# A change to a kernel

A Trainium2 kernel in Tile. Each change is traced through the code before it is run; then its result is given, and at the end why.

## The inputs

From the reference program:

~~~python
D_MODEL = 1024
BATCH = 1
SEQ = 256
DEPTH = 2
HEAD_DIM = 64
D_MIX = D_MODEL
N_HEADS_TOTAL = D_MIX // HEAD_DIM
N_HEADS_DIL = N_HEADS_TOTAL // 2
N_LRU_BLOCKS = N_HEADS_TOTAL // 4
N_HEADS_SB = N_HEADS_TOTAL // 4
W_DIL = N_HEADS_DIL * HEAD_DIM
W_LRU = N_LRU_BLOCKS * HEAD_DIM
W_SB = N_HEADS_SB * HEAD_DIM
D_IN = 4 * W_DIL + 2 * W_LRU + 4 * W_SB
ROPE_DIM = HEAD_DIM // 4
ROPE_THETA = 500000.0
DILATED_PATTERNS = ((128, 1), (512, 4), (2048, 16))
CONV_WIDTH = 4
LRU_C = 8.0
Q_BLOCK = 128
EPS = 1e-6
kernel_name = 'hybrid_dilated_rglru_stickbreaking'
_drawn_inputs = setup_inputs
def setup_inputs(seed: int = 0) -> dict:
    key = jax.random.key(seed)
    ks = jax.random.split(key, 13)
    f32 = jnp.float32
    x = jax.random.normal(ks[0], (BATCH, SEQ, D_MODEL), f32)
    norm_gain = 1.0 + 0.02 * jax.random.normal(ks[1], (DEPTH, D_MODEL), f32)
    w_in = jax.random.normal(ks[2], (DEPTH, D_MODEL, D_IN), f32) * D_MODEL ** -0.5
    conv_w = jax.random.normal(ks[3], (DEPTH, CONV_WIDTH, W_LRU), f32) * CONV_WIDTH ** -0.5
    conv_b = 0.01 * jax.random.normal(ks[4], (DEPTH, W_LRU), f32)
    gate_a_w = jax.random.normal(ks[5], (DEPTH, N_LRU_BLOCKS, HEAD_DIM, HEAD_DIM), f32) * HEAD_DIM ** -0.5
    gate_a_b = 0.01 * jax.random.normal(ks[6], (DEPTH, N_LRU_BLOCKS, HEAD_DIM), f32)
    gate_x_w = jax.random.normal(ks[7], (DEPTH, N_LRU_BLOCKS, HEAD_DIM, HEAD_DIM), f32) * HEAD_DIM ** -0.5
    gate_x_b = 0.01 * jax.random.normal(ks[8], (DEPTH, N_LRU_BLOCKS, HEAD_DIM), f32)
    u = jax.random.uniform(ks[9], (DEPTH, W_LRU), f32, minval=0.9, maxval=0.999)
    a0 = u ** (1.0 / LRU_C)
    lru_lambda = jnp.log(a0) - jnp.log1p(-a0)
    w_out = jax.random.normal(ks[10], (DEPTH, D_MIX, D_MODEL), f32) * D_MIX ** -0.5
    final_gain = 1.0 + 0.02 * jax.random.normal(ks[11], (D_MODEL,), f32)
    return {'x': x, 'norm_gain': norm_gain, 'w_in': w_in, 'conv_w': conv_w, 'conv_b': conv_b,
            'gate_a_w': gate_a_w, 'gate_a_b': gate_a_b, 'gate_x_w': gate_x_w, 'gate_x_b': gate_x_b,
            'lru_lambda': lru_lambda, 'w_out': w_out, 'final_gain': final_gain}
def setup_inputs(seed=0):
    import zlib
    import numpy as np
    out = dict(_drawn_inputs(seed))
    spreads = {}
    factors = {'norm_gain': 4.688,
     'conv_b': 3.54,
     'gate_a_b': 29.979,
     'gate_x_b': 26.581,
     'final_gain': 8.008}
    for name, (base, spread) in spreads.items():
        noise = np.random.default_rng([zlib.crc32(name.encode()), seed]).standard_normal(out[name].shape)
        drawn = base * np.exp(spread * noise) if base else spread * noise
        out[name] = __import__('jax').numpy.asarray(drawn.astype(out[name].dtype))
    for name, factor in factors.items():
        out[name] = (out[name] * factor).astype(out[name].dtype)
    return out
~~~

## The kernel

This version passes the check below.

~~~python
from contextlib import ExitStack
import numpy as np
import concourse.bass as bass
import concourse.tile as tile
from concourse import mybir
from concourse._compat import with_exitstack
F32 = mybir.dt.float32
F32R = mybir.dt.float32r
BF16 = mybir.dt.bfloat16
AF = mybir.ActivationFunctionType
ALU = mybir.AluOpType
P = 128
S = 256
D = 1024
L = 2
NT = S // P
NK = D // P
HD = 64
NHA = 8
NHC = 4
EPS = 1e-6
LRU_C = 8.0
BIG = 1e30
NCH = 18
AHEAD = 2
WST = 5
SCR = 7
LATE = 320
WARM = 7
C_DG = 0
C_ID = 127
C_NM = 256
C_W = 640
SM_P = 16
SM_W = 512
SHUF = list(range(8, 16)) + list(range(0, 8)) + list(range(16, 32))
CH_AV, CH_CV, CH_CQ, CH_CK, CH_BX, CH_CG, CH_BG, CH_AG, CH_O = 0, 2, 3, 4, 7, 10, 11, 12, 14
CH_AQ, CH_AK = (5, 8), (6, 9)
PAIRED = ((), (CH_CQ, CH_CK, CH_AQ[0], CH_AK[0], CH_BX, CH_AQ[1], CH_AK[1]))
@with_exitstack
def trunk_kernel(ctx: ExitStack, tc: tile.TileContext, x, first_x, first, wpack, prm_d, gatew, gains, consts, rope, out):
    nc = tc.nc
    act, dve, pe, gps = nc.scalar, nc.vector, nc.tensor, nc.gpsimd
    cst = ctx.enter_context(tc.tile_pool(name="cst", bufs=1))
    wst = ctx.enter_context(tc.tile_pool(name="wst", bufs=WST))
    wsp = ctx.enter_context(tc.tile_pool(name="wsp", bufs=4))
    sb = ctx.enter_context(tc.tile_pool(name="sb", bufs=1))
    wk = ctx.enter_context(tc.tile_pool(name="wk", bufs=2))
    pp = ctx.enter_context(tc.tile_pool(name="pp", bufs=3, space=bass.MemoryType.PSUM))
    at = ctx.enter_context(tc.tile_pool(name="at", bufs=4, space=bass.MemoryType.PSUM))
    yp = ctx.enter_context(tc.tile_pool(name="yp", bufs=1, space=bass.MemoryType.PSUM))
    def bank(pool, tag):
        return pool.tile([P, 512], F32, name=tag, tag=tag)
    def scr(w):
        return wk.tile([P, 512], F32, name="scr", tag="scr", bufs=SCR)[:, 0:w]
    nosync = mybir.DependencyInfo(mybir.DependencyClass.NoSync, mybir.DependencyReason.DATA)
    def dep(inst, on):
        tc.add_manual_dep(inst.ins, on.ins.name, nosync)
        return inst
    loaded = {"load": None, "users": []}
    def table(name, behind=()):
        load = act.preload_act_table_set(name)
        for u in (*loaded["users"], *behind):
            dep(load, u)
        loaded["load"], loaded["users"] = load, []
    def tab(*a, **k):
        i = dep(act.activation(*a, **k), loaded["load"])
        loaded["users"].append(i)
        return i
    def v2(a, n=2):
        return a.rearrange("p (b t) -> p b t", b=n)
    LN_EXP, SIGM = "natural_log_exp_and_others", "sigmoid_and_others"
    ctx.enter_context(tc.manual_schedule(engines={mybir.EngineType.PE}))
    def x_tile():
        xx = sb.tile([P, NK, 2, S], F32R, name="xx", tag="xx")
        return xx, xx[:, :, 0, :], xx[:, :, 1, :]
    xx, xh, xl = x_tile()
    split = {}
    def load_chunk(l, c):
        hi = wsp.tile([P, 2048], F32R, name="whi", tag="whi")
        lo = wsp.tile([P, 2048], F32R, name="wlo", tag="wlo")
        for i in range(2):
            st = wst.tile([P, 1024], F32, name="st", tag="st")
            nc.sync.dma_start(out=st, in_=wpack[l, c][:, i * 1024:(i + 1) * 1024])
            for j in range(0, 1024, 512):
                ws, ss = slice(i * 1024 + j, i * 1024 + j + 512), slice(j, j + 512)
                split[l, c] = act.activation(hi[:, ws], st[:, ss], AF.Copy)
                dve.tensor_sub(lo[:, ws], st[:, ss], hi[:, ws].bitcast(F32))
        return hi, lo
    order = [(l, c) for l in range(L) for c in range(NCH) if l > 0 or c > CH_CV]
    ready = {}
    pending = list(order)
    def ask(l, c, ahead=AHEAD):
        last = order.index((l, c)) + ahead
        while pending and order.index(pending[0]) <= last:
            i = pending.pop(0)
            ready[i] = load_chunk(*i)
    def weights(l, c, ahead=AHEAD):
        ask(l, c, ahead)
        return ready.pop((l, c))
    cold = sb.tile([P, 512], BF16, name="cold", tag="th")
    dve.memset(cold, 0.0)
    x0 = sb.tile([P, S + NK], F32, name="x0", tag="it")
    st0 = wst.tile([P, 1024], F32, name="st", tag="st")
    nc.sync.dma_start(out=x0, in_=first_x)
    act.dma_start(out=st0[:, S:S + 256], in_=first[0][:, S:S + 256])
    nc.sync.dma_start(out=st0[:, S + 256:S + 512], in_=first[0][:, S + 256:S + 512])
    act.dma_start(out=st0[:, S + 512:1024], in_=first[0][:, S + 512:1024])
    table(LN_EXP)
    av_ps = [bank(at, "s") for _ in range(NT)]
    cv_bk = [bank(pp, "pp") for _ in range(NT)]
    warm = bank(yp, "y")
    for i in range(WARM):
        pe.matmul(warm, cold[:, 0:P], cold, start=True, stop=True)
    pair = None
    for k in range(NK):
        st = st0 if k == 0 else wst.tile([P, 1024], F32, name="st", tag="st")
        if k > 0:
            nc.sync.dma_start(out=st, in_=first[k])
        x_in = x0 if k == 0 else st
        g = x0[:, S + k:S + k + 1]
        if k % 2 == 0:
            pair = [wsp.tile([P, 2048], F32R, name=n, tag=n) for n in ("whi", "wlo")]
        o = k % 2 * 768
        hi, lo = [a[:, o:o + 768] for a in pair]
        w = st[:, S:1024]
        act.activation(xh[:, k, :], x_in[:, 0:S], AF.Copy, scale=g)
        for c0, c1 in {0: ((0, 256), (256, 512)), 1: ((0, 512),)}.get(k, ()):
            dve.tensor_copy(hi[:, c0:c1], w[:, c0:c1])
        if k < 2:
            act.activation(hi[:, 512:768], w[:, 512:768], AF.Copy)
        else:
            act.activation(hi, w, AF.Copy)
        dve.scalar_tensor_tensor(xl[:, k, :], x_in[:, 0:S], g, xh[:, k, :].bitcast(F32), ALU.mult, ALU.subtract)
        for c0, c1 in ((0, 512), (512, 768)) if k < 2 else ((0, 768),):
            dve.tensor_sub(lo[:, c0:c1], w[:, c0:c1], hi[:, c0:c1].bitcast(F32))
        parts = ((av_ps, 0, 0, 256), (av_ps, 0, 256, 512)) if k == 0 else ((av_ps, 0, 0, 512),)
        parts += ((cv_bk, 512, 512, 768),)
        terms = tuple(enumerate(((xh, hi), (xl, hi), (xh, lo))))
        seq = [(i, p) for i in terms for p in parts] if k < 2 else [(i, p) for p in parts for i in terms]
        for (i, (a, b)), (ps, base, c0, c1) in seq:
            for t in range(NT):
                pe.matmul(ps[t][:, c0 - base:c1 - base], a[:, k, t * P:(t + 1) * P], b[:, c0:c1],
                          start=k == 0 and i == 0 and c0 == base, stop=k == NK - 1 and i == 2,
                          skip_group_check=True)
    prm_t = cst.tile([P, L * SM_P], F32, name="prm_t")
    nc.sync.dma_start(out=prm_t, in_=prm_d)
    ready[pending.pop(0)] = load_chunk(0, CH_CQ)
    xres = cst.tile([P, NT, D], F32, name="xres")
    for t in range(NT):
        nc.sync.dma_start(out=xres[:, t, :], in_=x[t * P:(t + 1) * P, :])
    con = cst.tile([P, C_W], F32, name="con")
    ident = con[:, C_ID:C_ID + P]
    nmask = con[:, C_NM:C_NM + 384]
    diag = con[:, C_DG:C_DG + 255]
    nc.sync.dma_start(out=con, in_=consts)
    tiny = cst.tile([P, 1], F32, name="tiny")
    dve.memset(tiny, 1e-19)
    ones = cst.tile([P, P], F32, name="ones")
    dve.memset(ones, 1.0)
    def rms_stats(t, eng):
        sq = wk.tile([P, 2], F32, name="sq", tag="sq", bufs=2)
        for i in range(2):
            act.activation(scr(512), xres[:, t, i * 512:(i + 1) * 512], AF.Square, accum_out=sq[:, i:i + 1])
        ss = wk.tile([P, 1], F32, name="ss", tag="ss", bufs=2)
        eng.tensor_scalar(ss, sq[:, 0:1], 1.0 / D, EPS, ALU.mult, ALU.add)
        ln = wk.tile([P, 1], F32, name="lnv", tag="lnv", bufs=2)
        tab(ln, sq[:, 1:2], AF.Ln, bias=ss, scale=1.0 / D)
        rstd = wk.tile([P, 1], F32, name="rstd", tag="rstd", bufs=4)
        tab(rstd, ln, AF.Exp, scale=-0.5)
        return rstd
    def split_psum(ps, hi, lo):
        act.activation(hi, ps, AF.Copy)
        dve.tensor_sub(lo, ps, hi.bitcast(F32))
    def mm3(ps, lhs, rhs, ks, first, last):
        lh, ll = lhs
        rh, rl = rhs
        seq = [(a, b, k) for a, b in ((lh, rh), (lh, rl), (ll, rh)) for k in ks]
        for i, (a, b, k) in enumerate(seq):
            pe.matmul(ps, a(k), b(k), start=first and i == 0, stop=last and i == len(seq) - 1)
    last = {}
    def finish(t, n2):
        ot = last["ot", t, n2] = scr(512)
        x_t = xres[:, t, n2 * 512:n2 * 512 + 512]
        if n2 == 0:
            sq = wk.tile([P, 3], F32, name="sq3", tag="sq3", bufs=2)
            last["sq", t] = sq, wk.tile([P, 1], F32, name="ss", tag="ss", bufs=2)
        sq, ss = last["sq", t]
        if n2 == 0:
            act.activation(scr(512), x_t, AF.Square, accum_out=sq[:, 0:1])
            gps.tensor_scalar(ss, sq[:, 0:1], 1.0 / D, EPS, ALU.mult, ALU.add)
            dve.tensor_mul(ot, x_t, last["gf"][:, 0:512])
            return
        c, late = 0, ss
        if t == 1:
            c, late = LATE, sq[:, 2:3]
            dve.tensor_tensor_reduce(scr(c), x_t[:, 0:c], x_t[:, 0:c], 1.0 / D, ss, ALU.mult, ALU.add, late)
        act.activation(scr(512 - c), x_t[:, c:512], AF.Square, scale=D ** -0.5, accum_out=sq[:, 1:2])
        dve.tensor_mul(ot, x_t, last["gf"][:, 512:1024])
        ln = wk.tile([P, 1], F32, name="lnv", tag="lnv", bufs=2)
        tab(ln, sq[:, 1:2], AF.Ln, bias=late)
        rstd = wk.tile([P, 1], F32, name="rstd", tag="rstd", bufs=4)
        tab(rstd, ln, AF.Exp, scale=-0.5)
        for half, queue in ((0, nc.sync), (1, act)):
            o = last["ot", t, half]
            if half == 0:
                dve.tensor_scalar(o, o, rstd, None, ALU.mult)
            else:
                act.activation(o, o, AF.Copy, scale=rstd)
            queue.dma_start(out=out[t * P:(t + 1) * P, half * 512:half * 512 + 512], in_=o)
    def normed(t):
        rstd = rms_stats(t, gps)
        xns = []
        for half in range(2):
            xn = scr(512)
            cs = slice(half * 512, half * 512 + 512)
            dve.scalar_tensor_tensor(xn, xres[:, t, cs], rstd, gn[:, cs], ALU.mult, ALU.mult)
            xns.append(xn)
        return xns
    def turn(xns, t, hi, lo):
        for half, xn in enumerate(xns):
            tp = bank(at, "s")
            for j in range(4):
                pe.transpose(tp[:, j * P:(j + 1) * P], xn[:, j * P:(j + 1) * P], ident)
            ks = slice(half * 4, half * 4 + 4)
            split_psum(tp.rearrange("p (k c) -> p k c", k=4),
                       hi[:, ks, t * P:(t + 1) * P], lo[:, ks, t * P:(t + 1) * P])
    c8 = cst.tile([P, L * 2], F32, name="c8")
    nc8 = cst.tile([P, L * 2], F32, name="nc8")
    def log_sigmoid_lambda():
        lam = prm_t.rearrange("p (q j) -> p q j", q=2 * L)[:, :, 7:8].rearrange("p b j -> p (b j)")
        def tn(name):
            return wk.tile([P, L * 2], F32, name=name, tag=name, bufs=1)
        lneg, labs, e, d2, sv, s2, acc, lmin = [tn(f"ls{i}") for i in range(8)]
        gps.tensor_scalar(lneg, lam, -1.0, None, ALU.mult)
        dve.tensor_tensor(labs, lam, lneg, ALU.max)
        tab(e, labs, AF.Exp, scale=-1.0)
        gps.tensor_scalar(d2, e, 2.0, None, ALU.add)
        dve.reciprocal(d2, d2)
        gps.tensor_mul(sv, e, d2)
        gps.tensor_mul(s2, sv, sv)
        n = 8
        gps.memset(acc, 2.0 / (2 * n + 1))
        for j in range(n - 1, -1, -1):
            gps.tensor_mul(acc, acc, s2)
            gps.tensor_scalar(acc, acc, 2.0 / (2 * j + 1), None, ALU.add)
        gps.tensor_mul(acc, acc, sv)
        dve.tensor_scalar(lmin, lam, 0.0, None, ALU.min)
        gps.tensor_sub(c8, lmin, acc)
        gps.tensor_scalar(c8, c8, LRU_C, None, ALU.mult)
        gps.tensor_scalar(nc8, c8, -1.0, None, ALU.mult)
    rp = cst.tile([P, 2, S], F32, name="rp")
    rp0 = cst.tile([P, 2, S], F32, name="rp0")
    rb = cst.tile([P, S], F32, name="rb")
    gn = cst.tile([P, D], F32, name="gn", tag="gn")
    for l in range(L):
        prm = prm_t[:, l * SM_P:(l + 1) * SM_P].rearrange("p (b j) -> p b j", b=2)
        if l > 0:
            xx, xh, xl = next_x
        ys = {}
        def y_half(h):
            ys[h] = [sb.tile([P, 4, S], F32R, name=n, tag=f"{n}{h}") for n in ("yh", "yl")]
        y_half(0)
        def proj_a(ps, w, t, kb, nk, cw, first, last):
            v = [a.rearrange("p (k c) -> p k c", c=cw) for a in w]
            ts_ = slice(t * P, t * P + P)
            mm3(ps, [lambda k, a=a: a[:, kb + k, ts_] for a in (xh, xl)],
                [lambda k, a=a: a[:, k, :] for a in v], range(nk), first, last)
        def proj_b(c, mid=None, to=None, sc=1.0):
            pair = c in PAIRED[l]
            hi, lo = [a.rearrange("p (k c) -> p k c", c=256) for a in weights(l, c, AHEAD - 1 if mid else AHEAD)]
            if pair:
                flat = None if to is not None else scr(512)
                to = v2(flat) if to is None else to
            else:
                flat = bank(pp, "pp")
            for b in range(2):
                cs = slice(b * P, b * P + P)
                if pair:
                    ps = bank(pp, "pp")
                    seq = [(0, k) for k in range(NK - 1)] + [(1, k) for k in range(NK)] + [(0, NK - 1)]
                    for i, (is_lo, k) in enumerate(seq):
                        if is_lo:
                            pe.matmul(ps[:, 0:S], lo[:, k, cs], xh[:, k, :], start=False, stop=False,
                                      skip_group_check=True)
                        else:
                            pe.matmul(ps, hi[:, k, cs], xx[:, k].rearrange("p h t -> p (h t)"), start=i == 0,
                                      stop=i == len(seq) - 1, skip_group_check=True)
                    low = wk.tile([P, S], F32, name="low", tag="low", bufs=2)
                    act.activation(low, ps[:, S:2 * S], AF.Copy, scale=sc)
                    if sc == 1.0:
                        dve.tensor_add(to[:, b, :], ps[:, 0:S], low)
                    else:
                        dve.scalar_tensor_tensor(to[:, b, :], ps[:, 0:S], sc, low, ALU.mult, ALU.add)
                else:
                    mm3(flat[:, b * 256:(b + 1) * 256], [lambda k, a=a: a[:, k, cs] for a in (hi, lo)],
                        [lambda k, a=a: a[:, k, :] for a in (xh, xl)], range(NK), True, True)
                if b == 0 and mid:
                    mid()
                    ask(l, c)
            return flat
        def proj_to(dst, c, mid=None, sc=1.0):
            if l > 0 and c in PAIRED[l]:
                proj_b(c, mid, dst, sc)
            else:
                scaled(dst, proj_b(c, mid), sc)
        def rows(ps, b=2):
            return v2(ps, b), rb.rearrange("p (o t) -> p o t", o=1).broadcast_to([P, b, S])
        if l > 0:
            xn1 = normed(1)
            av_w = [weights(l, CH_AV + i, 1 - i) for i in range(2)]
            cv_w = weights(l, CH_CV, 0)
            av_ps, cv_ps = [], bank(pp, "pp")
            for t in range(NT):
                av_ps.append(bank(at, "s"))
                for i in range(2):
                    proj_a(av_ps[t], av_w[i], t, 4 * i, 4, 512, i == 0, i == 1)
                if t == 0:
                    turn(xn1, 1, xh, xl)
                proj_a(cv_ps[:, t * 256:(t + 1) * 256], cv_w, t, 0, 8, 256, True, True)
            cv_bk = [cv_ps[:, t * 256:(t + 1) * 256] for t in range(NT)]
        if l == 0:
            rstd0 = [rms_stats(t, dve) for t in range(NT)]
        def rows_of_rstd():
            rb_ps = bank(yp, "y")
            for t in range(NT):
                dg = scr(P)
                dve.tensor_scalar(dg, ident, rstd0[t], None, ALU.mult)
                pe.matmul(rb_ps[:, t * P:(t + 1) * P], ones, dg, start=True, stop=True)
            dve.tensor_copy(rb, rb_ps[:, 0:S])
        va = sb.tile([P, NT, 512], F32, name="va", tag="va")
        vc = sb.tile([P, NT, 256], F32, name="vc", tag="vc")
        for t in range(NT):
            sc = rstd0[t] if l == 0 else 1.0
            act.activation(va[:, t, :], av_ps[t], AF.Copy, scale=sc)
            act.activation(vc[:, t, :], cv_bk[t][:, 0:256], AF.Copy, scale=sc)
        def scaled(dst, ps, sc=1.0):
            if l == 0:
                a, b = rows(ps)
                dve.scalar_tensor_tensor(dst, a, sc, b, ALU.mult, ALU.mult)
            else:
                act.activation(dst, v2(ps), AF.Copy, scale=sc)
        if l == 0:
            nc.sync.dma_start(out=rp, in_=rope)
        gw_t = sb.tile([P, SM_W], F32, name="gw_t", tag="gw_t")
        nc.sync.dma_start(out=gw_t, in_=gatew[:, l, :])
        gw = gw_t.rearrange("p (g b c) -> p g b c", g=2, b=2)
        def silu(dst, ps):
            sg = v2(scr(512))
            src = v2(ps)
            if l == 0:
                src = v2(scr(512))
                scaled(src, ps)
            tab(sg, src, AF.Sigmoid)
            dve.tensor_mul(dst, src, sg)
        def emit_y(src, gate, k0, n):
            dst = v2(scr(n * S), n)
            dve.tensor_mul(dst, src, gate)
            yh, yl = [v[:, k0 % 4:k0 % 4 + n, :] for v in ys[k0 // 4]]
            act.activation(yh, dst, AF.Copy)
            dve.tensor_sub(yl, dst, yh.bitcast(F32))
        def head(h):
            return slice((h % 2) * HD, (h % 2) * HD + HD), h // 2, slice(h * HD, (h + 1) * HD)
        def values(vt, wts, h0, y=None):
            y = bank(yp, "y") if y is None else y
            for p in (0, 2):
                for s0, o in ((0, 0), (1, 128)):
                    for i in (p, p + 1):
                        hr, _, hs = head(h0 + i)
                        pe.matmul(y[hr, p * 128 + o:p * 128 + 256], vt[:, s0, hs], wts[i][s0],
                                  start=s0 == 0, stop=s0 == 1)
            return v2(y)
        qc = sb.tile([P, 2, S], F32, name="qc", tag="q1")
        kc = sb.tile([P, 2, S], F32, name="kc", tag="k1")
        zs, sw = {}, {}
        halves = ((0, slice(0, 128)), (1, slice(128, 384)))
        def sb_scores():
            for p in (0, 2):
                for h in (p, p + 1):
                    zs[h] = bank(at, "s")
                for t, cs in halves:
                    for h in (p, p + 1):
                        hr, hb, _ = head(h)
                        pe.matmul(zs[h][:, cs], qc[hr, hb, t * P:(t + 1) * P], kc[hr, hb, 0:(t + 1) * P],
                                  start=t == 0, stop=True, skip_group_check=True)
            table(SIGM, [split[l, CH_AK[0]]])
            for h in range(NHC):
                z = zs[h][:, 0:384]
                bt, om = scr(384), scr(384)
                tab(om, z, AF.Sigmoid, scale=-1.0)
                tab(bt, z, AF.Sigmoid)
                w = sw[h] = wk.tile([P, 384], F32, name="sw", tag="sw", bufs=4)
                gps.memset(w[:, 127::256], 0.0)
                for lo, n in ((0, 127), (128, 255)):
                    dve.tensor_tensor_scan(w[:, lo:lo + n][:, ::-1], om[:, lo + 1:lo + 1 + n][:, ::-1],
                                           diag[:, 255 - n:255][:, ::-1], 0.0, ALU.mult, ALU.add)
                dve.tensor_mul(w, bt, w)
        def turned(tiles, h0, gs, to):
            for g in gs:
                tp = bank(at, "s")
                for i in range(4):
                    h, j = divmod(4 * g + i, 3)
                    pe.transpose(tp[:, i * P:(i + 1) * P], tiles[h0 + h][:, j * P:(j + 1) * P], ident)
                act.activation(to[g], tp, AF.Copy)
        def turned_tile():
            wv = wk.tile([P, 1536], F32, name="wv", tag="wv", bufs=1)
            return [wv[:, i:i + 512] for i in range(0, 1536, 512)], by_head(wv[:, 0:1024], wv[:, 1024:1536])
        def by_head(a, b):
            first = [a[:, 0:384], a[:, 384:768], None, b[:, 128:512]]
            parts = [h if h is None else (h[:, 0:256], h[:, 256:384]) for h in first]
            parts[2] = a[:, 768:1024], b[:, 0:128]
            return parts
        def rotate(ps, tiles, h0, tag):
            dst = tiles[h0] = sb.tile([P, 2, S], F32, name=tag, tag=tag)
            rt_ = rp0 if l == 0 else rp
            cc, ss = [rt_[:, i:i + 1, :].broadcast_to([P, 2, S]) for i in range(2)]
            sw = scr(512)
            dve.stream_shuffle(sw, ps, SHUF)
            dve.tensor_mul(dst, v2(ps), cc)
            dve.tensor_mul(v2(sw), v2(sw), ss)
            dve.tensor_add(dst, dst, v2(sw))
        qT, kT = {}, {}
        prob = {}
        def dil_scores(h0):
            sps = {}
            for p in (h0, h0 + 2):
                for h in (p, p + 1):
                    sps[h] = bank(at, "s")
                for t, cs in halves:
                    for h in (p, p + 1):
                        hr, hb, _ = head(h - h0)
                        pe.matmul(sps[h][:, cs], qT[h0][hr, hb, t * P:(t + 1) * P], kT[h0][hr, hb, 0:(t + 1) * P],
                                  start=True, stop=True)
            shifted = {}
            for h in range(h0, h0 + 4):
                xs = scr(384)
                mn = wk.tile([P, 2], F32, name="mn", tag="mn", bufs=4)
                for t, cs in halves:
                    dve.tensor_tensor_reduce(xs[:, cs], sps[h][:, cs], nmask[:, cs], -0.125, 3e38,
                                             ALU.add, ALU.min, mn[:, t:t + 1])
                shifted[h] = xs, mn
            return shifted
        def dil_softmax(shifted):
            for h, (xs, mn) in shifted.items():
                pr = wk.tile([P, 384], F32, name="pr", tag="pr", bufs=4)
                den = wk.tile([P, 2], F32, name="den", tag="den", bufs=4)
                for t, cs in halves:
                    tab(pr[:, cs], xs[:, cs], AF.Exp, bias=mn[:, t:t + 1], scale=-1.0, accum_out=den[:, t:t + 1])
                dve.reciprocal(den, den)
                for t, cs in halves:
                    dve.tensor_scalar(pr[:, cs], pr[:, cs], den[:, t:t + 1], None, ALU.mult)
                prob[h] = pr
        def dil_transposes(h0):
            if h0 == 0:
                a = sb.tile([P, 1024], F32, name="pa", tag="yh1")
                b = sb.tile([P, 512], F32, name="pb", tag="yl1")
                to, heads = (a[:, 0:512], a[:, 512:1024], b), by_head(a, b)
            else:
                to, heads = turned_tile()
            turned(prob, h0, range(3), to)
            return heads
        bxp = sb.tile([P, 2, 259], F32, name="bxp", tag="bxp")
        xc = sb.tile([P, 2, S], F32, name="xc", tag="xc")
        xs = sb.tile([P, 2, S], F32, name="xs", tag="xs")
        rt = sb.tile([P, 2, S], F32, name="rt", tag="rt")
        it = sb.tile([P, 2, S], F32, name="it", tag="it")
        th = sb.tile([P, 2, S], F32, name="th", tag="th")
        bg = sb.tile([P, 2, S], F32, name="bg", tag="bg")
        ag = sb.tile([P, 4, S], F32, name="ag", tag="ag")
        cg = sb.tile([P, 2, S], F32, name="cg", tag="cg")
        def conv(mid):
            dve.memset(bxp[:, :, 0:3], 0.0)
            proj_to(bxp[:, :, 3:259], CH_BX, mid)
            for b in range(2):
                dve.tensor_scalar(xc[:, b, :], bxp[:, b, 3:259], prm[:, b, 3:4], prm[:, b, 4:5], ALU.mult, ALU.add)
                for j in (2, 1, 0):
                    dve.scalar_tensor_tensor(xc[:, b, :], bxp[:, b, j:j + 256], prm[:, b, j:j + 1], xc[:, b, :],
                                             ALU.mult, ALU.add)
            for j in range(2):
                gps.dma_start(out=xs[j * HD:(j + 1) * HD], in_=xc[(1 - j) * HD:(2 - j) * HD])
        def lru_gates():
            gps_ = [bank(at, "s") for _ in range(2)]
            for b in range(2):
                for g, src in enumerate((xc, xs)):
                    for j in range(2):
                        to, of = [slice(i * HD, (i + 1) * HD) for i in (j, j ^ g)]
                        pe.matmul(gps_[g][to, b * 256:(b + 1) * 256], gw[of, g, b, to], src[of, b, :],
                                  start=True, stop=True, skip_group_check=True)
            for g, dst in ((0, rt), (1, it)):
                for b in range(2):
                    tab(dst[:, b, :], gps_[g][:, b * 256:(b + 1) * 256], AF.Sigmoid, bias=prm[:, b, 5 + g:6 + g])
            for b in range(2):
                o = 2 * l + b
                tab(th[:, b, :], rt[:, b, :], AF.Tanh, scale=nc8[:, o:o + 1])
        def lru_scan():
            av = sb.tile([P, 2, S], F32, name="av", tag="bxp")
            for b in range(2):
                o = 2 * l + b
                tab(av[:, b, :], rt[:, b, :], AF.Exp, scale=c8[:, o:o + 1])
            dve.tensor_mul(it, it, xc)
            a2 = v2(scr(512))
            dve.tensor_mul(a2, av, av)
            dve.scalar_tensor_tensor(a2, a2, 1.0, th, ALU.add, ALU.mult)
            tab(th, a2, AF.Ln, bias=tiny)
            tab(th, th, AF.Exp, scale=0.5)
            dve.tensor_mul(it, it, th)
            for b in range(2):
                dve.tensor_tensor_scan(rt[:, b, :], av[:, b, :], it[:, b, :], 0.0, ALU.mult, ALU.add)
        if l == 0:
            log_sigmoid_lambda()
        if l > 0:
            proj_to(qc, CH_CQ, None, 0.125)
        else:
            cq_ps = proj_b(CH_CQ)
        if l == 0:
            ck_ps = proj_b(CH_CK, rows_of_rstd)
            scaled(qc, cq_ps, 0.125)
            scaled(kc, ck_ps)
        else:
            proj_to(kc, CH_CK)
        if l == 0:
            for i in range(2):
                dve.tensor_mul(rp0[:, i, :], rp[:, i, :], rb)
        rotate(proj_b(CH_AQ[0], sb_scores), qT, 0, "q0")
        rotate(proj_b(CH_AK[0]), kT, 0, "k0")
        sw_t, sw_heads = turned_tile()
        conv(lambda: turned(sw, 0, (0,), sw_t))
        turned(sw, 0, (1, 2), sw_t)
        y_c = {}
        def second():
            table(LN_EXP)
            dil_softmax(dil_scores(0))
        rotate(proj_b(CH_AQ[1], second), qT, 4, "q1")
        rotate(proj_b(CH_AK[1]), kT, 4, "k1")
        table(SIGM)
        cg_ps = proj_b(CH_CG)
        pts = dil_transposes(0)
        silu(cg, cg_ps)
        def third():
            lru_gates()
            emit_y(values(vc, sw_heads, 0), cg, 2, 2)
            y_c["y"] = values(va, pts, 0, bank(pp, "pp"))
            y_c["s"] = dil_scores(4)
        silu(bg, proj_b(CH_BG, third))
        y_half(1)
        table(LN_EXP)
        lru_scan()
        emit_y(rt, bg, 0, 2)
        dil_softmax(y_c["s"])
        ps = proj_b(CH_AG)
        table(SIGM)
        silu(ag[:, 0:2, :], ps)
        emit_y(y_c["y"], ag[:, 0:2, :], 4, 2)
        silu(ag[:, 2:4, :], proj_b(CH_AG + 1))
        table(LN_EXP)
        def out_mm(ps, w, t, half, ks, first, last):
            v = [a.rearrange("p (k c) -> p k c", c=512) for a in w]
            ts_ = slice(t * P, t * P + P)
            mm3(ps, [lambda k, a=a: a[:, k, ts_] for a in ys[half]],
                [lambda k, a=a: a[:, k, :] for a in v], ks, first, last)
        o_ps = {}
        for n2 in range(2):
            w = weights(l, CH_O + n2)
            for t in range(NT):
                o_ps[t, n2] = bank(at, "s") if (t, n2) == (0, 0) else bank(pp, "pp")
                out_mm(o_ps[t, n2], w, t, 0, range(4), True, False)
                if (t, n2) == (0, 0):
                    y_c["p"] = dil_transposes(4)
                if (t, n2) == (0, 1):
                    emit_y(values(va, y_c["p"], 4), ag[:, 2:4, :], 6, 2)
        if l > 0:
            gf = last["gf"] = cst.tile([P, D], F32, name="gf", tag="gn")
        nc.sync.dma_start(out=gn if l == 0 else gf, in_=gains[l:l + 1, :].broadcast_to([P, D]))
        ow = [weights(l, CH_O + 2 + n2) for n2 in range(2)]
        for t in range(NT):
            if t == 1 and l == 0:
                next_x = x_tile()
                xn0 = normed(0)
            for n2 in range(2):
                cs = slice(n2 * 512, n2 * 512 + 512)
                for ks in ((0, 1), (2, 3)):
                    out_mm(o_ps[t, n2], ow[n2], t, 1, ks, False, ks[0] == 2)
                    if (l, t, n2, ks[0]) == (0, 1, 1, 0):
                        turn(xn0, 0, *next_x[1:])
                parts = ((0, LATE), (LATE, 512)) if l > 0 and (t, n2) == (1, 1) else ((0, 512),)
                for c0, c1 in parts:
                    c = slice(n2 * 512 + c0, n2 * 512 + c1)
                    dve.tensor_add(xres[:, t, c], o_ps[t, n2][:, c0:c1], xres[:, t, c])
                if l > 0:
                    finish(t, n2)
def _shape_constants():
    f = np.float32
    con = np.zeros((P, C_W), f)
    con[:, C_ID:C_ID + P] = np.eye(P, dtype=f)
    nm = np.full((P, 384), -8 * BIG, f)
    for t0, c0, n in ((0, 0, 128), (128, 128, 256)):
        d = (t0 + np.arange(P))[:, None] - np.arange(n)[None, :]
        c = (d <= 128).astype(int) + (d % 4 == 0) + (d % 16 == 0)
        c = np.where(d >= 0, c, 0)
        nm[:, c0:c0 + n] = np.where(c > 0, 8 * np.log(np.maximum(c, 1).astype(np.float64)), -8 * BIG)
    con[:, C_NM:C_NM + 384] = nm
    return con
def _rope_table():
    f = np.float32
    pos = np.arange(S, dtype=f)
    inv = f(500000.0) ** (-np.arange(0, 16, 2, dtype=f) / f(16))
    ang = (pos[:, None] * inv[None, :]).astype(f)
    cos, sin = np.cos(ang).T, np.sin(ang).T
    tab = np.zeros((P, 2, S), f)
    tab[:, 0] = 1.0
    for h in range(2):
        r = h * HD
        tab[r:r + 8, 0] = tab[r + 8:r + 16, 0] = cos
        tab[r:r + 8, 1] = -sin
        tab[r + 8:r + 16, 1] = sin
    return tab
def _pack_weights(w_in, w_out):
    wp = np.empty((L, NCH, P, 2048), np.float32)
    narrow = ((CH_CV, 3072), (CH_BX, 2048), (CH_BG, 2304), (CH_AG, 1536), (CH_AG + 1, 1792), (CH_CG, 3328),
              (CH_CQ, 2560), (CH_CK, 2816), (CH_AQ[0], 0), (CH_AQ[1], 256), (CH_AK[0], 512), (CH_AK[1], 768))
    yk = (4, 5, 6, 7, 0, 1, 2, 3)
    for l in range(L):
        wi = w_in[l].reshape(NK, P, 3584)
        for h in range(2):
            wp[l, CH_AV + h] = wi[4 * h:4 * h + 4, :, 1024:1536].transpose(1, 0, 2).reshape(P, 2048)
        for c, col in narrow:
            wp[l, c] = wi[:, :, col:col + 256].transpose(1, 0, 2).reshape(P, 2048)
        wo = w_out[l].reshape(NK, P, D)
        for h in range(2):
            for n in range(2):
                blk = np.stack([wo[k, :, n * 512:n * 512 + 512] for k in yk[4 * h:4 * h + 4]])
                wp[l, CH_O + 2 * h + n] = blk.transpose(1, 0, 2).reshape(P, 2048)
    return wp
def _pack_small(conv_w, conv_b, gate_a_w, gate_a_b, gate_x_w, gate_x_b, lru_lambda):
    pr = np.zeros((P, L * SM_P), np.float32)
    gw = np.zeros((P, L, SM_W), np.float32)
    for l in range(L):
        for b in range(2):
            r = slice(b * P, b * P + P)
            o = l * SM_P + 8 * b
            pr[:, o:o + 4] = conv_w[l][:, r].T
            pr[:, o + 4] = conv_b[l][r]
            pr[:, o + 5] = gate_a_b[l].reshape(-1)[r]
            pr[:, o + 6] = gate_x_b[l].reshape(-1)[r]
            pr[:, o + 7] = lru_lambda[l][r]
            for g, w in enumerate((gate_a_w, gate_x_w)):
                c = (g * 2 + b) * P
                for j in range(2):
                    gw[(j ^ g) * HD:((j ^ g) + 1) * HD, l, c + j * HD:c + (j + 1) * HD] = w[l, 2 * b + j]
    return pr, gw
def _arrays(x, norm_gain, w_in, conv_w, conv_b, gate_a_w, gate_a_b, gate_x_w, gate_x_b,
            lru_lambda, w_out, final_gain):
    x, norm_gain, w_in, conv_w, conv_b, gate_a_w, gate_a_b, gate_x_w, gate_x_b, lru_lambda, w_out, final_gain = [
        np.asarray(a) for a in (x, norm_gain, w_in, conv_w, conv_b, gate_a_w, gate_a_b, gate_x_w, gate_x_b,
                                lru_lambda, w_out, final_gain)]
    x2 = x.reshape(S, D)
    pr, gw = _pack_small(conv_w, conv_b, gate_a_w, gate_a_b, gate_x_w, gate_x_b, lru_lambda)
    return {
        "x_in": np.ascontiguousarray(x2),
        "first_x": np.concatenate([x2.T[0:P], norm_gain[0].reshape(NK, P).T], 1),
        "first": np.concatenate([x2.T.reshape(NK, P, S), w_in[0].reshape(NK, P, 3584)[:, :, 1024:1536],
                                 w_in[0].reshape(NK, P, 3584)[:, :, 3072:3328]], 2),
        "w_pack": _pack_weights(w_in, w_out),
        "prm": pr,
        "gate_w": gw,
        "gains": np.concatenate([norm_gain[1:], final_gain[None]], 0),
        "consts": _shape_constants(),
        "rope": _rope_table(),
    }
def kernel(x, norm_gain, w_in, conv_w, conv_b, gate_a_w, gate_a_b, gate_x_w, gate_x_b,
           lru_lambda, w_out, final_gain):
    import concourse.bacc as bacc
    from concourse.bass_utils import run_bass_kernel_spmd
    arrays = _arrays(x, norm_gain, w_in, conv_w, conv_b, gate_a_w, gate_a_b, gate_x_w, gate_x_b,
                     lru_lambda, w_out, final_gain)
    nc = bacc.Bacc("TRN2", target_bir_lowering=False, num_devices=1)
    args = [nc.dram_tensor(n, a.shape, F32, kind="ExternalInput").ap() for n, a in arrays.items()]
    args.append(nc.dram_tensor("out", (S, D), F32, kind="ExternalOutput").ap())
    with tile.TileContext(nc) as tc:
        trunk_kernel(tc, *args)
    r = run_bass_kernel_spmd(nc, [arrays], core_ids=[0])
    return r.results[0]["out"].reshape(1, S, D)
~~~

## The check

Each version is built for the chip and then run in the instruction-level simulator with its race detector on. The run must end, and the outputs must be finite and agree with the reference within bounds. A version can fail by a data race, a semaphore race, a deadlock, NaN or inf, wrong values, a read of memory that it has not written, or a refusal by the build. The simulator fills memory that was never written with NaN and refuses most reads of bytes that still belong to an earlier tile. Tile gives a tile its slot at its first write; tiles of one tag take their slots in the order in which the code first writes them, while other ready work may be reordered; a deadlock over slots is found when the kernel is built.

## Change 1, to the kernel above

~~~diff
--- before.py
+++ after.py
@@ -395,12 +395,14 @@
                     dve.tensor_tensor_scan(w[:, lo:lo + n][:, ::-1], om[:, lo + 1:lo + 1 + n][:, ::-1],
                                            diag[:, 255 - n:255][:, ::-1], 0.0, ALU.mult, ALU.add)
                 dve.tensor_mul(w, bt, w)
-        def turned(tiles, h0, gs, to):
+        def turned(tiles, h0, gs, to, rows=((0, P),)):
             for g in gs:
-                tp = bank(at, "s")
+                tp = bank(at, "s") if g < 2 or len(rows) == 1 else bank(pp, "pp")
                 for i in range(4):
                     h, j = divmod(4 * g + i, 3)
-                    pe.transpose(tp[:, i * P:(i + 1) * P], tiles[h0 + h][:, j * P:(j + 1) * P], ident)
+                    for r0, r1 in rows:
+                        pe.transpose(tp[:, i * P + r0:i * P + r1], tiles[h0 + h][r0:r1, j * P:(j + 1) * P],
+                                     ident[r0:r1, r0:r1])
                 act.activation(to[g], tp, AF.Copy)
         def turned_tile():
             wv = wk.tile([P, 1536], F32, name="wv", tag="wv", bufs=1)
@@ -524,10 +526,10 @@
         rotate(proj_b(CH_AQ[0], sb_scores), qT, 0, "q0")
         rotate(proj_b(CH_AK[0]), kT, 0, "k0")
         sw_t, sw_heads = turned_tile()
-        conv(lambda: turned(sw, 0, (0,), sw_t))
-        turned(sw, 0, (1, 2), sw_t)
+        conv(None)
         y_c = {}
         def second():
+            turned(sw, 0, range(3), sw_t, ((0, HD), (HD, P)))
             table(LN_EXP)
             dil_softmax(dil_scores(0))
         rotate(proj_b(CH_AQ[1], second), qT, 4, "q1")
~~~

### Trace

1. Hunks.
- Hunk 1: `turned` gains `rows`. With two row ranges, group `g == 2` takes its bank from `pp` (3 bufs) instead of `at` (4 bufs). Each 128×128 transpose becomes one per `(r0, r1)`, with input partitions `r0:r1`, identity `ident[r0:r1, r0:r1]` and output `tp[:, i*P+r0 : i*P+r1]`. Default `rows` leaves `dil_transposes` as before.
- Hunk 2: `conv` loses its `mid`. All three `sw` groups move into `second`, the mid of `proj_b(CH_AQ[1])`, with `rows=((0,64),(64,128))`. Tags touched: `s`, `pp`, `wv`, `sw`, `whi`/`wlo`, `st`.

2. Values and shapes. Input [64,128], output [128,64], identity [64,64] on the same partitions as the input.
- g=0, i=0 (h=0, j=0): columns 0:64 get rows 0:64 transposed, columns 64:128 get rows 64:128.
- g=1, i=2: 6 → h=2, j=0, columns 256:320 and 320:384.
- g=2, i=3: 11 → h=3, j=2, columns 384:448 and 448:512.
All 512 columns are written before `act.activation(to[g], tp, AF.Copy)`. `ident[64:128, 64:128]` is a true identity. `sw[h]` is fully written in `sb_scores` (memset at 127 and 383, scans over 0:127 and 128:383). Start partitions 0 and 64 are among the positions 0/32/64/96 allowed for a tile. Executed one at a time, the result equals the old one.

3. Weight slots under `conv(None)`. `weights(l, c, AHEAD - 1 if mid else AHEAD)` now asks ahead 2 at chunk 7 (`CH_BX`), so chunks 7, 8, 9 are live: 3 of 4 `whi` slots. `proj_b(CH_AK[0])`, also without mid, had chunks 6, 7, 8. Chunk 9 takes the slot of chunk 5, whose matmuls are already issued. No cycle forms here.

4. `pp` slots inside `second`.
- l=0: `PAIRED[0]` is empty, so `flat = bank(pp, "pp")` for chunk 8 is live across the mid. The `g == 2` tile is a second live tile of three. The third slot belonged to an earlier projection, read by `scaled` or `rotate` on DVE before this point in the code. The `tp` is released by its ACT copy, which needs only PE work issued before it.
- l=1: chunk 8 is paired; `ps` for b=0 is released by `low` and `tensor_add`, traced before `mid()`. Then `tp`, then `ps` for b=1: three slots suffice.

5. `at` slots. The four `zs` banks are released by the sigmoids in `sb_scores`, long before. g=0 and g=1 take two slots; `dil_scores(0)` then takes four `sps`. The first two use free slots, the next two reuse the `tp` slots after the ACT copies of g=0 and g=1. Those copies precede `table(LN_EXP)` and the Exp calls and depend on nothing later. `wv` (1 buf) is first written in `second`, read in `third`, and the next `turned_tile` comes in `dil_transposes(4)`, after those reads. No deadlock over slots.

6. Do the split transposes share a bank safely? The PE order in one group is:
- T0: rows 0:64 → bank X, columns 0:64, output partitions 0:128.
- T1: rows 64:128 → bank X, columns 64:128, output partitions 0:128.
- T2: rows 0:64 → bank X, columns 128:192, and so on to T7.
The Trainium skill, "TensorE: Matmul & The Clock Gate", says a transpose is a matmul, that the row tile follows the operands' start partition, and that matmuls in different row groups run concurrently, a few ns apart. T0 sits at row 0 and T1 at row 64, both with 64 contraction rows: two row tiles of one tiling mode. Both write all four quadrants of bank X. The Trainium skill, "PSUM — Partial Sum Buffer", says different row tiles must not access one bank at the same time, that software has to separate them, and that disjoint columns of a bank × quadrant still collide. T0 and T1 write disjoint columns and read only `sw` and `ident`, so no data dependency puts a wait between them; two PE instructions get queue order only. In-order start and completion does not stop them overlapping. Nothing in `turned` adds a wait or a second bank. This is a PSUM bank conflict, first at l=0, g=0, i=0, and again on each neighbouring pair.

7. Contrast with existing row-tiled code. `sb_scores` and `dil_scores` give each head of a pair its own bank. `lru_gates` writes one bank from row tiles `of`, but to different output quadrants `to` within each b; across b, the pair (j=1 at b=0, j=0 at b=1) is split by other-bank matmuls and differs in quadrant. The new code has neither separation. The `pp` choice for g=2 separates groups, not the row halves inside a group.

8. Removed call. `turned(sw, 0, (1, 2), sw_t)` carried only Tile-derived waits, which are regenerated at the new place.

9. Weighing. Values, slots and initialisation close cleanly. The one fault found is the unseparated row-tile writes into one bank × quadrant, present in program order on every schedule. A build-time refusal of the same conflict, or a detector that ignores it, is possible but less likely. The forecast is a data race by PSUM bank conflict.

Verdict before the run: it fails with a data race (chance of passing: 22 in 100).

### Result

The version failed with a data race.

~~~text
PsumBankConflict: PSUM bank conflict (core 0): PE WRITE(s_816) and the earlier PE WRITE(s_816) both use PSUM bank 5, partitions 0-31, and nothing orders them: the earlier instruction is PE instruction #391 and engine PE is only synchronized with PE instructions through #270. PSUM collision: two Tensor Engine matmuls from different row tiles (stationary operands at SBUF partitions 0 and 64, tiling mode 64x128) write the same PSUM bank quadrant (partitions 0-127 and 0-127) without ordering. The PE array runs different row tiles of one tiling mode concurrently; on trn2 this is NRT error 1004 (PSUM_COLLISION) at 4 or more fp32 columns per matmul and silently wrong sums at 1-2 columns.
Prior Instruction I-817 :  PE Matmult wait:S[DMAHW0_49]>=48 out=[dt.float32@s_816_set:[[512, 128], [1, 64]]] in=[dt.float32@con_283_set+127:[[640, 64], [1, 64]], dt.float32@sw_570_set:[[384, 64], [1, 128]]] start_tensor_calc=True stop_tensor_calc=True is_transpose=True tile_size=(64, 128) tile_position=(0, 0) 
Current Instruction I-818 :  PE Matmult out=[dt.float32@s_816_set+64:[[512, 128], [1, 64]]] in=[dt.float32@con_283_set+41151:[[640, 64], [1, 64]], dt.float32@sw_570_set+24576:[[384, 64], [1, 128]]] start_tensor_calc=True stop_tensor_calc=True is_transpose=True tile_size=(64, 128) tile_position=(64, 0) 
~~~

## Trying a fix

Step 6 found this fault: I-817 and I-818 are the `i == 0` pair in `turned`, stationary partitions 0 and 64, both writing `s_816` in bank 5, with PE synchronized only through #270. A repair must give each row range its own bank.

~~~diff
--- before.py
+++ after.py
@@ -398,11 +398,12 @@
         def turned(tiles, h0, gs, to, rows=((0, P),)):
             for g in gs:
-                tp = bank(at, "s") if g < 2 or len(rows) == 1 else bank(pp, "pp")
+                tps = [bank(at, "s") if g < 2 or len(rows) == 1 else bank(pp, "pp") for _ in rows]
                 for i in range(4):
                     h, j = divmod(4 * g + i, 3)
-                    for r0, r1 in rows:
+                    for tp, (r0, r1) in zip(tps, rows):
                         pe.transpose(tp[:, i * P + r0:i * P + r1], tiles[h0 + h][r0:r1, j * P:(j + 1) * P],
                                      ident[r0:r1, r0:r1])
-                act.activation(to[g], tp, AF.Copy)
+                for tp, (r0, r1) in zip(tps, rows):
+                    act.activation(v2(to[g], 4)[:, :, r0:r1], v2(tp, 4)[:, :, r0:r1], AF.Copy)
         def turned_tile():
             wv = wk.tile([P, 1536], F32, name="wv", tag="wv", bufs=1)
~~~

Each live tile now receives one row tile, and its columns are copied after their last write; reuse waits for that copy. Groups 0 and 1 fill four `at` slots, which `dil_scores(0)` takes after the copies. Group 2 takes two `pp` slots beside `flat` at layer 0, three in all. The two copies cover every column of `to[g]` and read no unwritten one. The risks are the full `pp` pool and a conflict hidden behind the first; both look small. Chance of passing: 88 in 100.

The patched version passed the check.

The run confirms that separate banks for the two row ranges remove the conflict in the simulator; the patched version was not run on a chip. The patch cures the fault and keeps the split, the move into `second` and `pp` for group 2. It gives up two free `at` slots, so all four banks of `dil_scores(0)` wait for copies of groups 0 and 1. No run tested the move without the split. The sentence that a repair must give each row range its own bank was too strict: a wait between the two writes, or full 128-row transposes as before, would also satisfy the rule; neither was run.

## Why change 1 failed

The rule comes from the message and from the Trainium skill, "PSUM — Partial Sum Buffer": different row tiles of one tiling mode run concurrently and must not write one bank quadrant unless software separates them. The two agree that a chip is harmed: at 64 fp32 columns, above the threshold of 4, error 1004 is raised (not run on a chip). In the earlier kernel each transpose used all 128 rows with the full `ident`, so only one row tile wrote the bank.

The trace in hindsight. The forecast before the first run was right, and step 6 decided it. Step 7 holds on `lru_gates`: "split by other-bank matmuls and differs in quadrant". Per b the order is g=0 (j=0, 1), then g=1 (j=0, 1); j=1 writes partitions 64:128 and j=0 writes 0:64, and for each g two matmuls to the other bank stand between its b=0 and b=1 matmuls. The result settles step 9's doubts: the build accepted the kernel and the detector flagged the conflict. Step 5 rightly counts one `at` tile for each of groups 0 and 1 in change 1; the patched version takes two, and the pass shows that the slots still suffice.

To carry over. When a change splits a PE transpose or matmul by input partition range (here starts 0 and 64), check whether pieces from different row tiles write the same PSUM bank in the same 32-partition quadrant with nothing but queue order between them. Disjoint columns do not separate them; a PSUM tile for each row range does, and so does a wait for the earlier write to complete.
